# A change to a kernel

A Trainium2 kernel in raw Bass. Each change is traced through the code before it is run; then its result is given, and at the end why.

## The inputs

From the reference program:

~~~python
D_MODEL = 1024
BATCH = 1
SEQ = 512
DEPTH = 2
HEAD_DIM = 64
GM_GROUPS = 4
GM_CHUNK = 128
GM_WIDTH = GM_GROUPS * HEAD_DIM
DA_HEADS = 4
DA_QK_DIM = HEAD_DIM // 2
DA_V_DIM = HEAD_DIM
DA_QK_WIDTH = DA_HEADS * 2 * DA_QK_DIM
DA_WIDTH = DA_HEADS * DA_V_DIM
NSA_HEADS = 8
NSA_KV_GROUPS = 2
NSA_WIDTH = NSA_HEADS * HEAD_DIM
NSA_KV_WIDTH = NSA_KV_GROUPS * HEAD_DIM
CMP_LEN = 32
CMP_STRIDE = 16
CMP_HIDDEN = 256
SLC_LEN = 64
SLC_TOPK = 16
WIN = 512
FORCE_BONUS = 1000.0
Q_BLOCK = 128
SLC_Q_BLOCK = 64
D_FF = 2816
ROPE_THETA = 10000.0
EPS = 1e-6
N_MOD = 9
D_MIX = GM_WIDTH + DA_WIDTH + NSA_WIDTH
IN_WIDTHS = (GM_WIDTH, GM_WIDTH,
             DA_QK_WIDTH, DA_QK_WIDTH, DA_WIDTH,
             NSA_WIDTH, NSA_KV_WIDTH, NSA_KV_WIDTH, NSA_KV_WIDTH,
             NSA_KV_WIDTH, NSA_KV_WIDTH, NSA_KV_WIDTH, 3 * NSA_HEADS)
D_IN = 2 * GM_WIDTH + 2 * DA_QK_WIDTH + DA_WIDTH + NSA_WIDTH + 6 * NSA_KV_WIDTH + 3 * NSA_HEADS
DEPTH_2 = 1
D_MIX_2 = D_MODEL
def setup_inputs(seed=0):
    out = dict(first_inputs(seed))
    for name, value in second_inputs(seed + 1).items():
        if name != "x":
            out[name + "_2"] = value
    return out
def setup_inputs(seed=0):
    import zlib
    import numpy as np
    out = dict(_drawn_inputs(seed))
    spreads = {}
    factors = {'gm_ln_g': 5.217, 'da_lambda': 8.0, 'da_sub_g': 4.984, 'nsa_cmp_pe': 28.253}
    for name, (base, spread) in spreads.items():
        noise = np.random.default_rng([zlib.crc32(name.encode()), seed]).standard_normal(out[name].shape)
        drawn = base * np.exp(spread * noise) if base else spread * noise
        out[name] = __import__('jax').numpy.asarray(drawn.astype(out[name].dtype))
    for name, factor in factors.items():
        out[name] = (out[name] * factor).astype(out[name].dtype)
    return out
~~~

## The kernel

This version passes the check below. Parts that the changes do not touch are left out, as marked.

~~~python
import math
from contextlib import ExitStack
import numpy as np
import concourse.bass as bass
from concourse import mybir
F32 = mybir.dt.float32
U32 = mybir.dt.uint32
F32R = mybir.dt.float32r
BF16 = mybir.dt.bfloat16
ALU = mybir.AluOpType
ACT = mybir.ActivationFunctionType
X = mybir.AxisListType.X
P = 128
D = 1024
S = 512
L = 2
KD = D // P
TT = S // P
FF = 2816
KF = FF // P
HD = 64
NC = (S - 32) // 16 + 1
EPS = 1e-6
LN_EPS = 1e-5
# ... lines 25 to 27 left out
TOP = 16
# ... lines 29 to 35 left out
P_BADA, P_NG, P_LNG, P_BS, P_SUBG, P_LAMV, P_PE, P_ALL = 0, 72, 96, 352, 608, 609, 737, 784
Q_CAW, Q_CAB, Q_NG, Q_NB, Q_PSC, Q_CCW, Q_L1G, Q_L1B, Q_FG, Q_ALL = 0, 62, 64, 66, 68, 70, 76, 84, 92, 112
GU, DQ, DK, NQ, KC, VC, KS, KW, NZ = 0, 2, 4, 6, 10, 12, 14, 15, 16
TG, TD, TVS, TVW, TGT, NTOK = 0, 256, 512, 640, 768, 792
class Chain:
# ... lines 41 to 45 left out
    def add(self, ins):
        ins.then_inc(self.sem, 1)
        self.n += 1
    def wait(self):
        self.eng.wait_ge(self.sem, self.base + self.n)
        if self.passed is not None:
            self.eng.sem_inc(self.passed, 1)
# ... lines 53 to 58 left out
    def leave(self, turns):
        assert self.n == self.per, (self.n, self.per)
        self.base, self.n = 0, self.outer + turns * self.per
def semaphores(nc, ctx, names, stage):
    sems = {}
    for n in names.split():
        n, _, many = n.partition("*")
        own = [ctx.enter_context(nc.semaphore(f"{stage}_{n}{k}" if many else f"{stage}_{n}")) for k in range(int(many or 1))]
        sems[n] = own if many else own[0]
    return sems
def zero(sp, sems):
    for own in sems.values():
        for s in own if isinstance(own, list) else [own]:
            sp.sem_clear(s)
class Handover:
    def __init__(self):
        self.before, self.now = None, None
    def take(self, nc, stage, names):
        ctx = ExitStack()
        self.now = (ctx, semaphores(nc, ctx, names, stage))
        return self.now[1]
# ... lines 80 to 82 left out
    def leave(self):
        if self.before is not None:
            self.before[0].close()
        self.before = self.now
def modulate(nc, T, link, n):
    c = slice(24 * n, 24 * n + 16)
    link(nc.vector.tensor_tensor(T.mod[:, c], T.raw[:, c], T.par[:, P_BADA + 24 * n:P_BADA + 24 * n + 16], ALU.add))
    link(nc.vector.scalar_tensor_tensor(T.gain[:, 8 * n:8 * n + 8], T.mod[:, 24 * n + 8:24 * n + 16], 1.0,
                                        T.par[:, P_NG + 8 * n:P_NG + 8 * n + 8], ALU.add, ALU.mult))
def modulate_gate(nc, T, link, n):
    c = slice(24 * n + 16, 24 * n + 24)
    link(nc.vector.tensor_tensor(T.mod[:, c], T.raw[:, c], T.par[:, P_BADA + 24 * n + 16:P_BADA + 24 * n + 24], ALU.add))
    if n != 1:
        link(nc.vector.tensor_scalar(T.mod[:, c], T.mod[:, c], 0.5, None, ALU.mult))
# ... lines 97 to 183 stand in the diff
    def __init__(self, nc, T, M, first):
        self.nc, self.T, self.M, self.first = nc, T, M, first
    def ahead(self, sp=None, act=None, pool=None, pe=None):
        if sp is not None:
            for j in range(2):
                sp.sem_inc(self.M["w_in"][j], 32)
        if act is not None:
            act.sem_inc(self.M["w_hi"], 3)
        if pool is not None:
            pool.sem_inc(self.M["w_lo"], 5)
        if pe is not None:
            pe.sem_inc(self.M["w_mm"], 4)
    def load(self, sp, i, j):
        sp.wait_ge(self.M["w_lo"], i * 4 + j + 1)
        sp.dma_start(self.T.wraw[:, j % 2], self.T.d["wts"][self.first + i * 4 + j]).then_inc(self.M["w_in"][j % 2], 16)
    def landed(self, sp, n):
        sp.wait_ge(self.M["w_in"][n % 2], 16 * (n // 2) + 16)
    def round(self, act, i, j):
        act.wait_ge(self.M["w_in"][j % 2], i * 32 + 16 * (j // 2) + 16)
        act.wait_ge(self.M["w_mm"], i * 4 + j + 1)
        self.nc.scalar.activation(self.T.whi[:, j % 4], self.T.wraw[:, j % 2], ACT.Copy).then_inc(self.M["w_hi"], 1)
    def rest(self, pool, i, j):
        pool.wait_ge(self.M["w_hi"], i * 4 + j + 1)
        self.nc.gpsimd.tensor_tensor(self.T.wlo[:, j % 4], self.T.wraw[:, j % 2], self.T.whi[:, j % 4].bitcast(F32),
                                     ALU.subtract).then_inc(self.M["w_lo"], 1)
# ... lines 209 to 214 left out
    def slices(self, pe, i, j, out, xh, xl, k0, kt, first, last, x_split):
        pe.wait_ge(self.M["w_lo"], i * 4 + j + 3)
# ... lines 217 to 221 left out
        mm.then_inc(self.M["w_mm"], 1)
    def times(self, pe, i, j, out, xh, xl):
        self.slices(pe, i, j, out, [xh[:, k] for k in range(KD)], [xl[:, k] for k in range(KD)], 0, KD, True, True, None)
    def pair(self, pe, out, xh, xl, x_hi, x_lo, n=0, done=0, order=range(KD)):
        pe.wait_ge(self.M["w_lo"], n + 4)
        for at, k in enumerate(order):
# ... lines 228 to 238 left out
def keep_busy(nc, T, pe, out, n, width=S):
    for _ in range(n):
        nc.tensor.matmul(out[:, 0:width], T.const[:, C_IDENT:C_IDENT + P], T.const[:, 0:width], start=True, stop=True,
                         skip_group_check=True)
HALVES = (slice(0, S // 2), slice(S // 2, S))
class Sums:
    def __init__(self, nc, T, M, acc, sq, ps):
        self.nc, self.T, self.M, self.acc, self.sq, self.ps = nc, T, M, acc, sq, ps
# ... lines 247 to 257 left out
    def add(self, pool, o):
        pool.wait_ge(self.M["n_sq"], o + 1)
        if o >= 2:
            pool.wait_ge(self.M["n_acc"], o - 1)
        self.nc.gpsimd.tensor_tensor(self.acc, self.acc, self.sq[:, o % 2], ALU.add).then_inc(self.M["n_acc"], 1)
# ... lines 263 to 269 left out
    def root(self, act):
# ... lines 271 to 275 left out
    def spread(self, pe):
        spread(self.nc, self.T, pe, self.M["n_rstd"], self.T.psN)
def token_sums(nc, T, out, x, first, last, tiles=range(TT)):
    for t in tiles:
        mm = nc.tensor.matmul(out[:, t:t + 1], x[:, t * P:(t + 1) * P], T.const[:, C_ONES:C_ONES + 1],
                              start=first and t == 0, stop=last and t == TT - 1, skip_group_check=True)
    return mm
def widen(nc, T, dve, sem):
    nc.vector.reciprocal(T.inv[:, :], T.root[:, :]).then_inc(sem, 1)
    dve.wait_ge(sem, 1)
    wide = T.wide[:, :].rearrange("p (t m) -> p t m", t=TT)
    for a in range(2):
        nc.vector.tensor_copy(wide[:, 2 * a:2 * a + 2], T.inv[:, 2 * a:2 * a + 2].unsqueeze(2).to_broadcast([P, 2, P])
                              ).then_inc(sem, 1)
def spread(nc, T, pe, sem, out):
    for t in range(TT):
        pe.wait_ge(sem, t // 2 + 2)
        mm = nc.tensor.matmul(out[:, t * P:(t + 1) * P], T.wide[:, t * P:(t + 1) * P], T.const[:, C_IDENT:C_IDENT + P],
                              start=True, stop=True, skip_group_check=True)
    return mm
N_SEMS = "n_u n_hi n_lo "
def norm_split(nc, T, M, u, hi, lo, gain, shift, act=None, dve=None):
    slots = u.shape[1]
    for k in range(KD + 1):
        if act is not None and k < KD:
            act.wait_ge(M["n_u"], k + 1)
            nc.scalar.activation(hi[:, k], u[:, k % slots], ACT.Identity, bias=shift[:, k:k + 1]).then_inc(M["n_hi"], 1)
        if dve is not None:
            if k < KD:
                if slots == 2 and k >= 2:
                    dve.wait_ge(M["n_lo"], k - 1)
                nc.vector.scalar_tensor_tensor(u[:, k % slots], T.xT[:, k], gain[:, k:k + 1], T.psN[:, :],
                                               ALU.mult, ALU.mult).then_inc(M["n_u"], 1)
            if k:
                dve.wait_ge(M["n_hi"], k)
                nc.vector.scalar_tensor_tensor(lo[:, k - 1], u[:, (k - 1) % slots], shift[:, k - 1:k],
                                               hi[:, k - 1].bitcast(F32), ALU.add,
                                               ALU.subtract).then_inc(M["n_lo"], 1)
def split(nc, M, x, hi, lo, dve):
    for k in range(KD):
        dve.wait_ge(M["x_hi"], k + 1)
        nc.vector.tensor_tensor(lo[:, k], x[:, k], hi[:, k].bitcast(F32), ALU.subtract).then_inc(M["x_lo"], 1)
FFN_T, PROJ_T, OUT_T = 2 * KF + 3 * KD, NZ, KD
FFN_SEMS = (N_SEMS + S_SEMS + Q_SEMS + "f_silu f_prod f_ahi f_act f_res f_par f_ch f_lam f_exp f_pre "
# ... lines 320 to 325 stand in the diff
    UP = 2 * KF
    PIECES = ((0, 8), (8, 7), (15, 7))
    EARLY = 0 if which else 7
    ahead = which and layer + 1 < L
    col0, dots = (0, 16 * ahead) if which else (16 + 4 * EARLY, 56 - 4 * EARLY)
    mod_layer = layer + which
# ... lines 332 to 339 stand in the diff
            ahe = c2.enter_context(nc.sbuf_tensor("f_ahe" + T.tag + str(which), [P, KF - KL, S], F32R))
            ale = c2.enter_context(nc.sbuf_tensor("f_ale" + T.tag + str(which), [P, KF - KL, S], F32R))
# ... lines 342 to 347 stand in the diff
        a32 = sb("f_a32", [P, 2, S])
        lt = sb("f_lt", [P, 16])
        some = sb("m_some", [P, 48])
        with ExitStack() as c2:
            hh = c2.enter_context(nc.sbuf_tensor("f_hh" + T.tag + str(which), [P, KD, S], F32R))
            hl = c2.enter_context(nc.sbuf_tensor("f_hl" + T.tag + str(which), [P, KD, S], F32R))
        wrow = sb("m_wrow", [P, 3, 2, D])
# ... lines 355 to 360 stand in the diff
        with nc.Block() as block:
            @block.sync
# ... lines 363 to 377 stand in the diff
                if ahead:
                    sp.dma_start(T.par[:, :], T.d["par"][layer + 1]).then_inc(M["f_par"], 16)
                for n in range(UP, UP + 3):
                    W.load(sp, n // 4, n % 4)
                rows = 0
                for o in range(KD):
                    while rows < dots // 2 and 2 * rows < sum(split[:o + 1]):
                        if rows < 3:
                            sp.wait_ge(M["w_mm"], UP + 4)
                        else:
                            sp.wait_ge(M["m_dot"], 4 * EARLY + 2 * (rows - 3) + 3)
                        sp.dma_start(wrow[:, rows % 3], T.d["ada"][mod_layer, col0 // 2 + rows]
                                     ).then_inc(M["m_row"][rows % 3], 16)
                        rows += 1
                    for n in range(UP + 3 + 3 * o, min(UP + 6 + 3 * o, FFN_T + 4)):
                        W.load(sp, n // 4, n % 4)
                W.load(sp, (FFN_T + 3) // 4, 3)
                for n in (2, 3):
                    W.landed(sp, FFN_T + n)
# ... lines 397 to 403 stand in the diff
                for o in range(KD):
                    for n in range(UP + 3 + 3 * o, UP + 6 + 3 * o):
                        W.rest(pool, n // 4, n % 4)
                    if 1 <= o < KD - 1:
                        Q.add(pool, o)
# ... lines 409 to 426 stand in the diff
                nc.scalar.activation(lt[:, 3:4], T.eps[:, 0:1], ACT.Sqrt).then_inc(M["f_pre"], 1)
                for o in range(KD):
                    for n in range(UP + 3 + 3 * o, UP + 6 + 3 * o):
                        W.round(act, n // 4, n % 4)
                    Q.square(act, o, M["f_res"])
                Q.root(act)
# ... lines 433 to 441 stand in the diff
                        pe.wait_ge(M["f_prod"], i * 2 + j // 2 + 1)
                        W.times(pe, i, j, ps[:, j], hh, hl)
                for o in range(KD):
                    if o >= 2:
                        pe.wait_ge(M["f_res"], o - 1)
                    for c, (k0, kt) in enumerate(PIECES):
# ... lines 448 to 450 left out
                        W.slices(pe, n // 4, n % 4, psD[:, o % 2], hi, lo, k0, kt, c == 0, c == 2,
                                 M["f_act"] if o == 0 else None)
                Q.total(pe, psD[:, 0])
                keep_busy(nc, T, pe, psD[:, 0], 4, P)
                Q.spread(pe)
# ... lines 456 to 462 stand in the diff
                    dve.wait_ge(M["w_mm"], i * 4 + 2 * g + 6)
                    nc.vector.tensor_tensor(a32[:, g], sg[:, g], ps[:, 2 * g + 1], ALU.mult).then_inc(M["f_prod"], 1)
                    dve.wait_ge(M["f_prod"], i * 2 + g + 3)
                    nc.vector.tensor_copy(hi, a32[:, g]).then_inc(M["f_ahi"], 1)
                    dve.wait_ge(M["f_ahi"], i * 2 + g + 1)
                    nc.vector.tensor_tensor(lo, a32[:, g], hi.bitcast(F32), ALU.subtract).then_inc(M["f_act"], 1)
                if EARLY:
                    with dve.Fori(0, EARLY) as i:
                        for g in range(2):
                            gated(i, g, ah[:, i * 2 + g], al[:, i * 2 + g])
                            dve.wait_ge(M["m_early"][g], i * 16 + 16)
# ... lines 474 to 476 left out
                        dve.wait_ge(M["m_dot"], i * 4 + 5)
                        nc.vector.tensor_copy(T.raw[:, bass.ds(i * 4 + 16, 4)], some[:, 0:4]).then_inc(M["m_raw"], 1)
# ... lines 479 to 496 left out
                for o in range(KD):
                    for _ in range(split[o]):
                        j = d // 2
                        dve.wait_ge(M["m_row"][j % 3], 16 * (j // 3) + 16)
# ... lines 501 to 527 left out
def proj_mix(nc, T, layer):
    with ExitStack() as ctx:
        M = T.sems.take(nc, "proj_mix", N_SEMS + S_SEMS + "p_rope p_wt p_hi p_lo p_tmm p_tout z_act z_dve "
                                "r_w r_rot r_t1 r_rope r_ch r_var r_root r_tri r_vn r_gelu r_sq r_sg r_y r_sig "
                                "c_w1 c_pe c_zero c_mm1 c_silu c_turn c_hid c_mm2 c_k c_rot")
        sb = lambda n, s, t=F32: ctx.enter_context(nc.sbuf_tensor(n + T.tag, s, t))
        hh = sb("p_hh", [P, KD, S], F32R)
        hl = sb("p_hl", [P, KD, S], F32R)
# ... lines 536 to 552 left out
        W = Stream(nc, T, M, layer * LAYER_T + FFN_T)
# ... lines 554 to 561 left out
        shift = T.mod[:, 24:32]
        norm = (nc, T, M, h, hh, hl, T.gain[:, 8:16], shift)
# ... lines 564 to 569 left out
        with nc.Block() as block:
# ... lines 571 to 591 left out
            def _(pool):
                W.ahead(pool=pool)
                def blocks(kv):
                    made = 8 * kv
                    for g in range(2):
                        pool.wait_ge(M["z_dve"], 2 * kv + g + 1)
                        src = T.z[:, (KC, VC)[kv] + g, :].rearrange("p (c l two) -> p l c two", two=2, l=8)
# ... lines 599 to 626 left out
            def _(act):
# ... lines 628 to 641 left out
                for s in range(ROPE0 + 1, PROJ_T + 1):
                    z = Z_ORDER[s - 1]
                    act.wait_ge(M["w_mm"], s + 4)
                    if z >= DQ:
                        scale = 32 ** -0.5 if DQ <= z < DK else 64 ** -0.5 if NQ <= z < NQ + 4 else 1.0
# ... lines 647 to 849 left out
def soft_attention(nc, T):
# ... lines 851 to 855 left out
    SLOTS, LAG = 4, 3
# ... lines 857 to 870 left out
    with ExitStack() as ctx:
        M = T.sems.take(nc, "soft_attention", "a_s a_nm a_e a_rc a_pr a_ch a_t a_te a_td a_pv a_o "
                                "a_cs a_cm a_ce a_cp a_ct a_cte a_gate b_sq b_sum b_mean b_root b_wide b_mm b_y")
# ... lines 874 to 883 left out
        sq = sb("a_sq", [P, 2, S])
        root = sb("a_root", [P, 16])
# ... lines 886 to 899 left out
            def _(sp):
                T.sems.zero_before(sp)
# ... lines 902 to 1050 left out
            def _(pool):
                def weigh(g):
                    _, t, i, s = place(g)
                    n = P * (i + 1)
                    q = g % SLOTS
                    at = TGT + 3 * t + 1 + s
                    pool.wait_ge(M["a_rc"], g - G0 + 1)
                    for h in range(2):
                        nc.gpsimd.tensor_scalar(pb[:, q, h, 0:n], pb[:, q, h, 0:n], rc[:, q, h:h + 1],
                                                T.tok[:, i, at + 12 * h:at + 12 * h + 1], ALU.mult,
                                                ALU.mult).then_inc(M["a_pr"], 1)
                for g in range(G0, G):
                    weigh(g)
# ... lines 1064 to 1172 left out
        M = T.sems.take(nc, "out_proj", S_SEMS + Q_SEMS + "x_hi x_lo o_res o_pre")
# ... lines 1174 to 1176 left out
        sq = ctx.enter_context(nc.sbuf_tensor("o_sq" + T.tag, [P, 2, S], F32))
        pre = ctx.enter_context(nc.sbuf_tensor("o_pre" + T.tag, [P, 16], F32))
        W = Stream(nc, T, M, at)
        ps = ctx.enter_context(nc.psum_tensor("o_ps" + T.tag, [P, 4, S], F32))
# ... lines 1181 to 1183 left out
            def _(sp):
                T.sems.zero_before(sp)
                W.ahead(sp=sp)
                for n in range(4, OUT_T + 4):
                    W.load(sp, n // 4, n % 4)
                for n in (2, 3):
                    W.landed(sp, OUT_T + n)
            @block.scalar
            def _(act):
                W.ahead(act=act)
                for k in range(KD):
                    nc.scalar.activation(yh[:, k], T.y[:, k], ACT.Copy).then_inc(M["x_hi"], 1)
                W.round(act, 0, 3)
                nc.scalar.activation(pre[:, 0:1], T.eps[:, 0:1], ACT.Sqrt).then_inc(M["o_pre"], 1)
                for o in range(KD):
                    n = o + 4
                    if n < OUT_T + 3:
                        W.round(act, n // 4, n % 4)
                    Q.square(act, o, M["o_res"])
                Q.root(act)
            @block.gpsimd
            def _(pool):
                W.ahead(pool=pool)
                W.rest(pool, 0, 3)
                for o in range(KD):
                    n = o + 4
                    if n < OUT_T + 3:
                        W.rest(pool, n // 4, n % 4)
                    if 1 <= o < KD - 1:
                        Q.add(pool, o)
            @block.tensor
            def _(pe):
                W.ahead(pe=pe)
                keep_busy(nc, T, pe, ps[:, 3], 1)
                W.pair(pe, ps, yh, yl, M["x_hi"], M["x_lo"])
                for n in range(2, OUT_T):
                    if n >= 4:
                        pe.wait_ge(M["o_res"], n - 3)
                    W.times(pe, n // 4, n % 4, ps[:, n % 4], yh, yl)
                Q.total(pe, ps[:, 0])
                keep_busy(nc, T, pe, ps[:, 0], 4, P)
                Q.spread(pe)
            @block.vector
            def _(dve):
                split(nc, M, T.y, yh, yl, dve)
                for o in range(KD):
                    dve.wait_ge(M["w_mm"], o + 5)
                    for t in (slice(0, S),) if o < KD - 1 else HALVES:
                        xt = T.xT[:, o, t]
                        nc.vector.scalar_tensor_tensor(xt, ps[:, o % 4, t], T.mod[:, o + 40:o + 41], xt, ALU.mult,
                                                       ALU.add).then_inc(M["o_res"], 1)
                Q.rstd(dve)
# ... lines 1236 to 1239 left out
def second_mix(nc, T):
# ... lines 1241 to 1243 left out
    PADA, PADP, PADC = 32, 16, 2
# ... lines 1245 to 1247 left out
    scale = HD ** -0.5
# ... lines 1249 to 1259 left out
        M = T.sems.take(nc, "second_mix", S_SEMS + "x_f x_hi x_lo p_wt v_tmm z_act z_dve "
                                "v_w v_pad v_diag v_ch v_conv v_dmm v_dc v_win v_pool v_mu v_cen v_sq v_var v_root v_rcp "
                                "v_nrm v_sc v_y k_c k_s k_sig k_scan k_w k_t k_te k_pv k_o "
                                "o_first o_piv o_low o_res n_acc n_sqa l_part l_mu l_msb l_cen l_cp l_sq l_sum l_var l_pre l_root n_rstd")
# ... lines 1264 to 1270 left out
        sg = sb("m_sg", [P, 2, S])
        chs = sb("m_chs", [P, 2, S])
        stay = sb("k_stay", [P, 2, sum(widths)])
        take = sb("k_take", [P, 2, sum(widths)])
# ... lines 1275 to 1282 left out
        first = sb("v_first", [P, 2, 16])
# ... lines 1284 to 1289 left out
        psD = T.psN
# ... lines 1291 to 1294 left out
        q1 = T.q1
        W = Stream(nc, T, M, L * LAYER_T)
# ... lines 1297 to 1301 left out
        def bank(name):
            return psZ[:, uses.index(name) % 2]
# ... lines 1304 to 1311 left out
            def _(sp):
                T.sems.zero_before(sp)
                W.ahead(sp=sp)
                sp.dma_start(pw[:, :, :], T.d["pw"]).then_inc(M["v_w"], 16)
                for n in range(4, 8):
                    W.load(sp, n // 4, n % 4)
                sp.dma_start(wt[:, :, :], T.d["wtok2"]).then_inc(M["p_wt"], 16)
                for n in range(8, MIX_T + 4):
                    W.load(sp, n // 4, n % 4)
                for n in (2, 3):
                    W.landed(sp, MIX_T + n)
# ... lines 1323 to 1549 left out
                def add(out, src, a, by):
                    nc.gpsimd.tensor_tensor(out[:, a, PADP:], src[:, a, PADP:], src[:, a, PADP - by:PADP + S - by],
                                            ALU.add).then_inc(M["v_win"], 1)
# ... lines 1553 to 1732 left out
def flat(tile, row, size, at=0):
    whole = tile[:, :, :].rearrange("p m k -> p (m k)")
    at = row * tile.shape[-1] + at
# ... lines 1736 to 1825 left out
        src = self.T.d["wts"][self.first + n].rearrange("p (a b) -> p a b", a=self.raw(n).shape[1])
# ... lines 1827 to 1831 left out
    def round(self, act, n):
        if n in AHEAD:
            act.wait_ge(self.M["w_ahead"][n - AHEAD[0]], 16)
        else:
            apart = sum(1 for a in AHEAD if a < n and a % 2 == n % 2)
            act.wait_ge(self.M["w_in"][n % 2], 16 * (n // 2 - apart) + 16)
        act.wait_ge(self.M["w_mm"], n + 1 if n < 6 else n + 3)
        hi = self.T.whi[:, self.at(n)].rearrange("p (a b) -> p a b", a=self.raw(n).shape[1])
        self.nc.scalar.activation(hi, self.raw(n), ACT.Copy).then_inc(self.M["w_hi"], 1)
    def rest(self, pool, n):
        pool.wait_ge(self.M["w_hi"], n + 1)
        hi = self.T.whi[:, self.at(n)].rearrange("p (a b) -> p a b", a=self.raw(n).shape[1])
        lo = self.T.wlo[:, self.at(n)].rearrange("p (a b) -> p a b", a=self.raw(n).shape[1])
        self.nc.gpsimd.tensor_tensor(lo, self.raw(n), hi.bitcast(F32), ALU.subtract).then_inc(self.M["w_lo"], 1)
# ... lines 1846 to 1852 left out
def peer(nc, T):
    NQ2 = 2 * PH
    GROUPS = TT * PH
    FIRST, PAIR, FOUR = 96, 2, 4
    LOW, TOPS, SPARE, OWN = 5, 4, 2, SLOTS_OWN
    PARTS = ((0, 4), (4, 4), (4, 8), (8, 8))
    STEP0, PER = 5, len(PARTS)
    ROWS = PAIR * PER
# ... lines 1861 to 1869 left out
    with ExitStack() as ctx:
        M = T.sems.take(nc, "peer", S_SEMS + f"w_ahead*5 x_t x_n x_hi x_lo e_keys e_q e_q0 e_s0 e_s1 e_sc e_sv e_top e_ch e_x e_xo x_c x_cp g_uv*{LOW + TOPS + OWN + SPARE} "
                                "g_dot g_gelu g_w g_diag g_mm g_ln g_wide g_lnp g_al g_ch g_st g_cp g_rt g_fin g_out g_end h_dif h_exp h_pick h_some")
        W = Queries(nc, T, M, L * LAYER_T + MIX_T)
        B, xtok = T.B, T.xtok
        xh, xl, keys, q, scores_kept = T.xh, T.xl, T.keys, T.q, T.kept
        dot, wgt, diag, aid = T.dot, T.wgt, T.diag, T.aid
        rest, st, mv = T.rest, T.st, T.mv
# ... lines 1878 to 1886 left out
        early = [own0 + i for i in range(OWN)] + [2, 4] + [spare0 + i for i in range(SPARE)]
        EARLY = len(early)
# ... lines 1889 to 1894 left out
        earlier = []
# ... lines 1896 to 1906 left out
        with nc.Block() as block:
# ... lines 1908 to 1959 left out
            def _(pe):
# ... lines 1961 to 1989 left out
                def widen(a):
                    pe.wait_ge(M["g_ln"], 16)
                    pe.wait_ge(M["e_q"], NQ2)
                    if a:
                        pe.wait_ge(M["e_sv"], NQ2)
                        pe.wait_ge(M["e_top"], NQ2)
                    for k in range(4):
                        one = T.const[0:8, C_IDENT + 4 * a + k:C_IDENT + 4 * a + k + 1].to_broadcast([8, P])
                        mm = nc.tensor.matmul((psQ, psS)[a][:, k // 2, k % 2 * 256:k % 2 * 256 + 256], one, lnrow, start=True,
                                              stop=True)
                    mm.then_inc(M["g_wide"], 1)
# ... lines 2001 to 2070 left out
            def _(act):
# ... lines 2072 to 2090 left out
                def weights(s):
# ... lines 2092 to 2097 left out
                    for k in range(size):
                        at = j0 % TOP + k
                        nc.scalar.activation(wgt[:, s % 4, k:k + 1], dot[:, s % 4, k:k + 1], ACT.Copy,
                                             scale=T.gates[:, j0 // TOP, at:at + 1]).then_inc(M["g_w"], 1)
# ... lines 2102 to 2104 left out
                    for k in range(size):
                        nc.scalar.activation(diag[:, s % 4, k], ident, ACT.Copy,
                                             scale=wgt[:, s % 4, k:k + 1]).then_inc(M["g_diag"], 1)
                for k in range(KD):
                    act.wait_ge(M["x_t"], k + 1)
                    nc.scalar.activation(T.xT[:, k], tmp[:, k % 2], ACT.Identity,
                                         scale=T.q1[:, Q_L1G + k:Q_L1G + k + 1],
                                         bias=T.q1[:, Q_L1B + k:Q_L1B + k + 1]).then_inc(M["x_n"], 1)
# ... lines 2113 to 2180 left out
            def _(dve):
# ... lines 2182 to 2202 left out
                def kept(u):
                    src, tv, ti = rest[:, 1], B["best"], B["pos"]
# ... lines 2205 to 2353 left out
def build(nc, d):
    T = Tensors()
    T.d = d
    T.sems = Handover()
    with ExitStack() as ctx:
        sb = lambda n, s: ctx.enter_context(nc.sbuf_tensor(n, s, F32))
        T.const = sb("const", [P, C_ALL])
        T.xT = sb("xT", [P, KD, S])
        T.q1 = sb("q1", [P, Q_ALL])
        T.eps = sb("eps", [P, 16])
        T.zero = sb("zero", [P, P])
        with ExitStack() as cw:
            T.wraw = cw.enter_context(nc.sbuf_tensor("wraw", [P, 2, D], F32))
            T.whi = cw.enter_context(nc.sbuf_tensor("whi", [P, 4, D], F32R))
            T.wlo = cw.enter_context(nc.sbuf_tensor("wlo", [P, 4, D], F32R))
# ... lines 2369 to 2371 left out
            T.psN = ctx.enter_context(nc.psum_tensor("psN", [P, S], F32))
# ... lines 2373 to 2407 left out
        T.low = sb("g_low", [P, 5, 2 * D])
        sb("g_hold", [P, 2 * S + TT * D + 4096 + SLOTS_OWN * 2 * D + 2048 + 2048 + 1024 + 3072 + 256 + 128 + small])
        T.top = sb("g_top", [P, 4, 2 * D])
        peer(nc, T)
def first_block(nc, T):
    with ExitStack() as c1:
        s1 = lambda n, s: c1.enter_context(nc.sbuf_tensor(n, s, F32))
        T.crow = s1("crow", [P, D])
        T.par = s1("par", [P, P_ALL])
        T.mod = s1("mod", [P, 80])
# ... lines 2418 to 2424 stand in the diff
            with ExitStack() as c2:
                s2 = lambda n, s: c2.enter_context(nc.sbuf_tensor(n + T.tag, s, F32))
                with ExitStack() as c3:
                    T.zr = c3.enter_context(nc.sbuf_tensor("p_zr" + T.tag, [P, 6, NTOK], F32R))
                T.z = s2("z", [P, NZ, S])
                T.tok = s2("tok", [P, TT, NTOK + 8])
# ... lines 2431 to 2451 left out
    for at, cos, sin, half in ((C_ROTD, C_COSD, C_SIND, 16), (C_ROTN, C_COSN, C_SINN, 32)):
# ... lines 2453 to 2478 left out
def tiles(w, cols):
    k, n = w.shape[0] // P, len(cols) // P
    return w[:, cols].reshape(k, P, n, P).transpose(2, 1, 0, 3).reshape(n, P, k * P)
def columns(v):
    return v.reshape(-1, P).T
def layouts(i):
    a = {}
    c = np.ascontiguousarray
    a["const"], a["rope"] = constants()
# ... lines 2488 to 2493 stand in the diff
        for n in range(3):
            par[l, :, P_NG + 8 * n:P_NG + 8 * n + 8] = columns(i["norm_g"][l, n])
        par[l, :, P_LNG:P_LNG + 256] = i["gm_ln_g"][l][None]
        par[l, :, P_BS:P_BS + 256] = np.repeat(i["gm_b_s"][l].reshape(2, 2, P), 64, axis=1).transpose(1, 0, 2).reshape(P, 256)
        par[l, :, P_SUBG] = np.tile(i["da_sub_g"][l], 2)
        par[l, :, P_LAMV:P_LAMV + 128] = i["da_lambda"][l].reshape(1, 128)
# ... lines 2500 to 2524 left out
                stream.append(tiles(i["w_in"][l], zc)[list(Z_ORDER)])
# ... lines 2526 to 2533 left out
def second_layouts(i, a):
    c = np.ascontiguousarray
    r = np.arange
    q1 = np.zeros((P, Q_ALL), np.float32)
    q1[:, Q_CAW:Q_CAW + 62] = i["conv_a_w_2"][0].reshape(31, 2, P).transpose(2, 1, 0).reshape(P, 62)
    q1[:, Q_CCW:Q_CCW + 6] = i["conv_c_w_2"][0].reshape(3, 2, P).transpose(2, 1, 0).reshape(P, 6)
    for at, n in ((Q_CAB, "conv_a_b_2"), (Q_NG, "norm_a_g_2"), (Q_NB, "norm_a_b_2"), (Q_PSC, "pool_scale_2"),
                  (Q_L1G, "ln1_g_2"), (Q_L1B, "ln1_b_2")):
# ... lines 2542 to 2563 left out
~~~

## The check

Each version is built for the chip and then run in the instruction-level simulator with its race detector on. The run must end, and the outputs must be finite and agree with the reference within bounds. A version can fail by a data race, a semaphore race, a deadlock, NaN or inf, wrong values, a read of memory that it has not written, or a refusal by the build. The simulator fills memory that was never written with NaN and refuses most reads of bytes that still belong to an earlier tile.

## Change 1, to the kernel above

~~~diff
--- before.py
+++ after.py
@@ -97,87 +97,184 @@
 def mod_dot(nc, T, dve, M, row, prod, out, d):
     dve.wait_ge(M["m_dot"], d + 1)
     nc.vector.tensor_tensor_reduce(prod, row, T.crow[:, :], 1.0, 0.0, ALU.mult, ALU.add, out).then_inc(M["m_dot"], 1)
-def first_modulation(nc, T):
-    ROWS = 8
-    with ExitStack() as ctx:
-        M = T.sems.take(nc, "first", "lc_c lc_silu lc_const lc_x*2 lc_par m_row*8 m_dot m_ch m_pre n_sq n_sum n_root n_rstd "
-                                "w_in*4 w_hi w_lo")
-        wrow = ctx.enter_context(nc.sbuf_tensor("m0_wrow", [P, ROWS, 2, D], F32))
-        prod = ctx.enter_context(nc.sbuf_tensor("m0_prod", [P, D], F32))
-        sq = ctx.enter_context(nc.sbuf_tensor("m0_sq", [P, 2, S], F32))
-        third = ctx.enter_context(nc.sbuf_tensor("m0_third", [P, D], F32))
-        pre = ctx.enter_context(nc.sbuf_tensor("m0_pre", [P, 16], F32))
-        psB = ctx.enter_context(nc.psum_tensor("m0_psB", [P, S], F32))
-        raws = [T.wraw[:, 0], T.wraw[:, 1], third[:, :]]
-        with nc.Block() as block:
-            @block.sync
-            def _(sp):
-                sp.dma_start(T.crow[:, :], T.d["c"]).then_inc(M["lc_c"], 16)
-                for j in range(ROWS):
-                    if j == 3:
-                        sp.dma_start(T.const[:, :], T.d["const"]).then_inc(M["lc_const"], 16)
-                        for n in range(3):
-                            sp.dma_start(raws[n], T.d["wts"][n]).then_inc(M["w_in"][n], 16)
-                    if j == 4:
-                        for a in range(2):
-                            sp.dma_start(T.xT[:, 4 * a:4 * a + 4], T.d["xT"][:, 4 * a:4 * a + 4]).then_inc(M["lc_x"][a], 16)
-                    sp.dma_start(wrow[:, j], T.d["ada"][0, j]).then_inc(M["m_row"][j], 16)
-                sp.dma_start(T.par[:, :], T.d["par"][0]).then_inc(M["lc_par"], 16)
-                sp.dma_start(T.q1[:, :], T.d["q1"]).then_inc(M["lc_par"], 16)
-                sp.wait_ge(M["w_lo"], 2)
-                sp.dma_start(T.wraw[:, 1], T.d["wts"][3]).then_inc(M["w_in"][3], 16)
-                sp.wait_ge(M["w_in"][3], 16)
-            @block.scalar
-            def _(act):
-                act.wait_ge(M["lc_c"], 16)
-                nc.scalar.activation(T.crow[:, :], T.crow[:, :], ACT.Silu).then_inc(M["lc_silu"], 1)
-                for n in range(3):
-                    act.wait_ge(M["w_in"][n], 16)
-                    nc.scalar.activation(T.whi[:, n], raws[n], ACT.Copy).then_inc(M["w_hi"], 1)
-                act.wait_ge(M["m_ch"], 3)
-                nc.scalar.activation(pre[:, 0:1], T.eps[:, 0:1], ACT.Sqrt).then_inc(M["m_pre"], 1)
-                for k in range(KD):
-                    act.wait_ge(M["lc_x"][k // 4], 16)
-                    if k >= 2:
-                        act.wait_ge(M["n_sum"], k - 1)
-                    nc.scalar.activation(sq[:, k % 2], T.xT[:, k], ACT.Square).then_inc(M["n_sq"], 1)
-                act.wait_ge(M["n_sum"], KD)
-                nc.scalar.activation(T.root[:, :], T.psN[:, 0:TT], ACT.Sqrt, bias=T.eps[:, 0:1]).then_inc(M["n_root"], 1)
-            @block.tensor
-            def _(pe):
-                pe.wait_ge(M["lc_const"], 16)
-                keep_busy(nc, T, pe, psB, 8)
-                for k in range(KD):
-                    pe.wait_ge(M["n_sq"], k + 1)
-                    token_sums(nc, T, T.psN, sq[:, k % 2], k == 0, k == KD - 1).then_inc(M["n_sum"], 1)
-                    keep_busy(nc, T, pe, psB, 1, 256)
-                spread(nc, T, pe, M["n_rstd"], T.psN)
-                pe.wait_ge(M["m_dot"], 2 * ROWS - 2)
-                keep_busy(nc, T, pe, psB, 3)
-            @block.vector
-            def _(dve):
-                link = Chain(dve, M["m_ch"])
-                link.add(nc.vector.memset(T.eps[:, 0:1], EPS))
-                link.add(nc.vector.memset(T.eps[:, 1:2], LN_EPS))
-                link(nc.vector.memset(T.zero[:, :], 0.0))
-                dve.wait_ge(M["lc_silu"], 1)
-                dve.sem_inc(M["m_dot"], 1)
-                for d in range(2 * ROWS):
-                    j = d // 2
-                    if d == 6:
-                        for n in range(3):
-                            dve.wait_ge(M["w_hi"], n + 1)
-                            nc.vector.tensor_tensor(T.wlo[:, n], raws[n], T.whi[:, n].bitcast(F32),
-                                                    ALU.subtract).then_inc(M["w_lo"], 1)
-                    if d == 12:
-                        dve.wait_ge(M["n_root"], 1)
-                        widen(nc, T, dve, M["n_rstd"])
-                    dve.wait_ge(M["m_row"][j], 16)
-                    mod_dot(nc, T, dve, M, wrow[:, j, d % 2], prod[:, :], T.raw[:, d:d + 1], d)
-                dve.wait_ge(M["m_dot"], 2 * ROWS + 1)
-                dve.wait_ge(M["lc_par"], 32)
-                modulate(nc, T, link, 0)
-        T.sems.leave()
+ON_PE = 6
+TRIO = 3
+def first_products(nc, T, wrow, own, hh, hl, u, prod, ps, psD):
+    third, fourth, sq, xr = own
+    SLOTS = xr.shape[1]
+    M = T.sems.take(nc, "first", "lc_c lc_col lc_silu lc_const lc_x*2 lc_par lc_rest m_row*16 m_dot m_ch m_pre m_pd m_sg m_bg "
+                            "n_sq n_sum n_root n_rstd n_xr n_v n_hi n_lo w_in*6 w_hi w_lo")
+    raws = [T.wraw[:, 0], T.wraw[:, 1], third[:, :], fourth[:, :]]
+    shift, gain, above = T.mod[:, 0:8], T.gain[:, 0:8], T.mod[:, 8:16]
+    scale_at = lambda k: KD + k
+    dot_order = [scale_at(0), scale_at(1), 6, 7] + [scale_at(k) for k in range(2, KD)]
+    with nc.Block() as block:
+        @block.sync
+        def _(sp):
+            def row(b):
+                src = T.d["adap"][b] if b < ON_PE else T.d["ada"][0, b // 2][:, b % 2]
+                sp.dma_start(wrow[:, b], src).then_inc(M["m_row"][b], 16)
+            def weights(n):
+                sp.dma_start(raws[n], T.d["wts"][n]).then_inc(M["w_in"][n], 16)
+            def x(a):
+                sp.dma_start(T.xT[:, 4 * a:4 * a + 4], T.d["xT"][:, 4 * a:4 * a + 4]).then_inc(M["lc_x"][a], 16)
+            sp.dma_start(T.ccol[:, :], T.d["ccol"]).then_inc(M["lc_col"], 16)
+            sp.dma_start(T.crow[:, :], T.d["c"]).then_inc(M["lc_c"], 16)
+            row(scale_at(0))
+            row(scale_at(1))
+            x(0)
+            row(6)
+            sp.dma_start(T.const[:, :], T.d["const"]).then_inc(M["lc_const"], 16)
+            sp.dma_start(T.par[:, 0:P_LNG], T.d["par"][0][:, 0:P_LNG]).then_inc(M["lc_par"], 16)
+            x(1)
+            row(0)
+            weights(0)
+            row(7)
+            weights(1)
+            row(1)
+            weights(2)
+            for k in range(2, KD):
+                row(scale_at(k))
+                if k < ON_PE:
+                    row(k)
+                if k == 4:
+                    weights(3)
+            for n in (4, 5):
+                sp.wait_ge(M["w_lo"], n - 3)
+                sp.dma_start(T.wraw[:, n - 4], T.d["wts"][n]).then_inc(M["w_in"][n], 16)
+            sp.dma_start(T.par[:, P_LNG:], T.d["par"][0][:, P_LNG:]).then_inc(M["lc_rest"], 16)
+            sp.dma_start(T.q1[:, :], T.d["q1"]).then_inc(M["lc_rest"], 16)
+            for n in (4, 5):
+                sp.wait_ge(M["w_in"][n], 16)
+            sp.wait_ge(M["lc_rest"], 32)
+        @block.scalar
+        def _(act):
+            act.wait_ge(M["lc_col"], 16)
+            nc.scalar.activation(T.ccol[:, :], T.ccol[:, :], ACT.Silu).then_inc(M["lc_silu"], 1)
+            act.wait_ge(M["lc_c"], 16)
+            nc.scalar.activation(T.crow[:, :], T.crow[:, :], ACT.Silu).then_inc(M["lc_silu"], 1)
+            act.wait_ge(M["m_ch"], 3)
+            nc.scalar.activation(T.eps[:, 12:13], T.eps[:, 0:1], ACT.Sqrt).then_inc(M["m_pre"], 1)
+            for k in range(KD):
+                act.wait_ge(M["lc_x"][k // 4], 16)
+                if k >= 2:
+                    act.wait_ge(M["n_sum"], k - 1)
+                nc.scalar.activation(sq[:, k % 2], T.xT[:, k], ACT.Square).then_inc(M["n_sq"], 1)
+            act.wait_ge(M["n_sum"], KD)
+            nc.scalar.activation(T.root[:, :], T.psN[:, 0:TT], ACT.Sqrt, bias=T.eps[:, 0:1]).then_inc(M["n_root"], 1)
+            def round_weights(n):
+                act.wait_ge(M["w_in"][n], 16)
+                nc.scalar.activation(T.whi[:, n], raws[n], ACT.Copy).then_inc(M["w_hi"], 1)
+            for n in range(TRIO):
+                round_weights(n)
+            act.wait_ge(M["lc_par"], 16)
+            act.wait_ge(M["m_bg"], 1)
+            for k in range(KD):
+                if k == 5:
+                    round_weights(3)
+                if k < ON_PE:
+                    act.wait_ge(M["m_pd"], k + 1)
+                    found = psD[:, 0, k:k + 1]
+                else:
+                    act.wait_ge(M["m_dot"], dot_order.index(k) + 2)
+                    found = T.raw[:, k:k + 1]
+                nc.scalar.activation(shift[:, k:k + 1], found, ACT.Identity,
+                                     bias=T.par[:, P_BADA + k:P_BADA + k + 1]).then_inc(M["m_sg"], 1)
+                at = scale_at(k)
+                act.wait_ge(M["m_dot"], dot_order.index(at) + 2)
+                nc.scalar.activation(gain[:, k:k + 1], T.raw[:, at:at + 1], ACT.Identity,
+                                     scale=T.par[:, P_NG + k:P_NG + k + 1], bias=above[:, k:k + 1]).then_inc(M["m_sg"], 1)
+                act.wait_ge(M["m_sg"], 2 * k + 2)
+                act.wait_ge(M["n_xr"], k + 1)
+                nc.scalar.activation(hh[:, k], xr[:, k % SLOTS], ACT.Identity, scale=gain[:, k:k + 1],
+                                     bias=shift[:, k:k + 1]).then_inc(M["n_hi"], 1)
+        @block.gpsimd
+        def _(pool):
+            def rest(n):
+                pool.wait_ge(M["w_hi"], n + 1)
+                nc.gpsimd.tensor_tensor(T.wlo[:, n], raws[n], T.whi[:, n].bitcast(F32), ALU.subtract).then_inc(M["w_lo"], 1)
+            for n in range(TRIO):
+                rest(n)
+            for k in range(KD):
+                pool.wait_ge(M["n_hi"], k + 1)
+                pool.wait_ge(M["n_v"], k + 1)
+                nc.gpsimd.tensor_tensor(hl[:, k], u[:, k % 2], hh[:, k].bitcast(F32), ALU.subtract).then_inc(M["n_lo"], 1)
+                if k == 5:
+                    rest(3)
+        @block.tensor
+        def _(pe):
+            def found(b):
+                pe.wait_ge(M["m_row"][b], 16)
+                for c in range(KD):
+                    mm = nc.tensor.matmul(psD[:, 0, b:b + 1], wrow[:, b, c * P:(c + 1) * P], T.ccol[:, c:c + 1],
+                                          start=c == 0, stop=c == KD - 1, skip_group_check=True)
+                mm.then_inc(M["m_pd"], 1)
+            def trio(k):
+                w = slice(k * P, (k + 1) * P)
+                pe.wait_ge(M["n_hi"], k + 1)
+                for j in range(TRIO):
+                    nc.tensor.matmul(ps[:, j], T.whi[:, j, w], hh[:, k], start=k == 0, stop=False)
+                    nc.tensor.matmul(ps[:, j], T.wlo[:, j, w], hh[:, k], start=False, stop=False)
+                pe.wait_ge(M["n_lo"], k + 1)
+                for j in range(TRIO):
+                    nc.tensor.matmul(ps[:, j], T.whi[:, j, w], hl[:, k], start=False, stop=k == KD - 1)
+            pe.wait_ge(M["lc_const"], 16)
+            keep_busy(nc, T, pe, psD[:, 1], 4)
+            for k in range(KD):
+                pe.wait_ge(M["n_sq"], k + 1)
+                token_sums(nc, T, T.psN, sq[:, k % 2], k == 0, k == KD - 1).then_inc(M["n_sum"], 1)
+                keep_busy(nc, T, pe, psD[:, 1], 1, 256)
+            pe.wait_ge(M["lc_silu"], 1)
+            found(0)
+            spread(nc, T, pe, M["n_rstd"], T.psN).then_inc(M["n_rstd"], 1)
+            found(1)
+            pe.wait_ge(M["w_lo"], TRIO)
+            for k in range(KD):
+                if k + 2 < ON_PE:
+                    found(k + 2)
+                trio(k)
+        @block.vector
+        def _(dve):
+            link = Chain(dve, M["m_ch"])
+            link.add(nc.vector.memset(T.eps[:, 0:1], EPS))
+            link.add(nc.vector.memset(T.eps[:, 1:2], LN_EPS))
+            link(nc.vector.memset(T.zero[:, :], 0.0))
+            dve.wait_ge(M["lc_silu"], 2)
+            dve.sem_inc(M["m_dot"], 1)
+            def dot(d):
+                b = dot_order[d]
+                dve.wait_ge(M["m_row"][b], 16)
+                mod_dot(nc, T, dve, M, wrow[:, b], prod, T.raw[:, b:b + 1], d)
+            def scaled(k):
+                if k >= SLOTS:
+                    dve.wait_ge(M["n_hi"], k - SLOTS + 1)
+                    dve.wait_ge(M["n_v"], k - SLOTS + 1)
+                nc.vector.tensor_tensor(xr[:, k % SLOTS], T.xT[:, k], T.psN[:, :], ALU.mult).then_inc(M["n_xr"], 1)
+            def moved(k):
+                dve.wait_ge(M["m_sg"], 2 * k + 2)
+                dve.wait_ge(M["n_xr"], k + 1)
+                if k >= 2:
+                    dve.wait_ge(M["n_lo"], k - 1)
+                nc.vector.tensor_scalar(u[:, k % 2], xr[:, k % SLOTS], gain[:, k:k + 1], shift[:, k:k + 1], ALU.mult,
+                                        ALU.add).then_inc(M["n_v"], 1)
+            for d in range(3):
+                dot(d)
+            dve.wait_ge(M["lc_par"], 16)
+            nc.vector.scalar_tensor_tensor(above, T.par[:, P_BADA + 8:P_BADA + 16], 1.0, T.par[:, P_NG:P_NG + 8], ALU.add,
+                                           ALU.mult).then_inc(M["m_bg"], 1)
+            dve.wait_ge(M["n_root"], 1)
+            widen(nc, T, dve, M["n_rstd"])
+            dot(3)
+            dve.wait_ge(M["n_rstd"], 4)
+            for k in range(2):
+                scaled(k)
+            for k in range(2, KD):
+                moved(k - 2)
+                scaled(k)
+                dot(k + 2)
+            moved(KD - 2)
+            moved(KD - 1)
+    T.sems.leave()
 S_SEMS = "w_in*2 w_hi w_lo w_mm "
 Q_SEMS = "n_sq n_acc n_sum n_root n_rstd "
 class Stream:
@@ -320,6 +417,7 @@
             "m_row*3 m_early*2 m_dot m_raw")
 LAYER_T = 2 * FFN_T + PROJ_T + OUT_T
 def ffn(nc, T, layer, which):
+    begun = layer == 0 and which == 0
     m = 2 * which
     shift, gain = T.mod[:, 24 * m:24 * m + 8], T.gain[:, 8 * m:8 * m + 8]
     gate = T.mod[:, 48 * which + 16:48 * which + 24]
@@ -332,8 +430,9 @@
     split = ((3, 3, 3, 3, 2, 2, 0, 0) if ahead else (0,) * KD) if which else (4, 4, 4, 4, 4, 4, 4, 0)
     KL = 16
     with ExitStack() as ctx:
-        M = T.sems.take(nc, f"ffn{which}", FFN_SEMS)
         sb = lambda n, s, t=F32: ctx.enter_context(nc.sbuf_tensor(n + T.tag + str(which), s, t))
+        with ExitStack() as c2:
+            wrow0 = c2.enter_context(nc.sbuf_tensor("m0_wrow" + T.tag + str(which), [P, 16, D], F32))
         ah = sb("f_ah", [P, KL, S], F32R)
         al = sb("f_al", [P, KL, S], F32R)
         with ExitStack() as c2:
@@ -342,6 +441,9 @@
         with ExitStack() as c2:
             erow = c2.enter_context(nc.sbuf_tensor("m_erow" + T.tag + str(which), [P, 2, 2, D], F32))
             eprod = c2.enter_context(nc.sbuf_tensor("m_eprod" + T.tag + str(which), [P, D], F32))
+        with ExitStack() as c2:
+            own = [c2.enter_context(nc.sbuf_tensor("m0_" + n + T.tag + str(which), s, F32))
+                   for n, s in (("third", [P, D]), ("fourth", [P, D]), ("sq", [P, 2, S]), ("xr", [P, 6, S]))]
         c3 = ctx.enter_context(ExitStack())
         c3.enter_context(nc.sbuf_tensor("f_hold" + T.tag + str(which), [P, 2 * (KF - KL), S], F32R))
         sg = sb("f_sg", [P, 2, S])
@@ -355,6 +457,9 @@
         prod = sb("m_prod", [P, D])
         ps = ctx.enter_context(nc.psum_tensor("f_ps" + T.tag + str(which), [P, 4, S], F32))
         psD = ctx.enter_context(nc.psum_tensor("f_psD" + T.tag + str(which), [P, 2, S], F32))
+        if begun:
+            first_products(nc, T, wrow0, own, hh, hl, sg, a32[:, :, :].rearrange("p a t -> p (a t)"), ps, psD)
+        M = T.sems.take(nc, f"ffn{which}", FFN_SEMS)
         W = Stream(nc, T, M, layer * LAYER_T + (FFN_T + PROJ_T + OUT_T if which else 0))
         Q = Sums(nc, T, M, a32[:, 0], sg, T.psN)
         norm = (nc, T, M, sg, hh, hl, gain, shift)
@@ -363,15 +468,22 @@
             def _(sp):
                 T.sems.zero_before(sp)
                 W.ahead(sp=sp)
+                if begun:
+                    for j in range(2):
+                        sp.sem_inc(M["w_in"][j], 16)
                 if EARLY:
-                    for g in range(2):
-                        sp.dma_start(erow[:, g], T.d["ada"][mod_layer, 8 + g]).then_inc(M["m_early"][g], 16)
-                    with sp.Fori(1, EARLY) as i:
-                        for j in range(4):
+                    def early(i, tiles):
+                        for j in tiles:
                             W.load(sp, i, j)
                         for g in range(2):
                             sp.wait_ge(M["m_dot"], i * 4 + 2 * g - 1)
                             sp.dma_start(erow[:, g], T.d["ada"][mod_layer, i * 2 + 8 + g]).then_inc(M["m_early"][g], 16)
+                    for g in range(2):
+                        sp.dma_start(erow[:, g], T.d["ada"][mod_layer, 8 + g]).then_inc(M["m_early"][g], 16)
+                    if begun:
+                        early(1, (2, 3))
+                    with sp.Fori(1 + begun, EARLY) as i:
+                        early(i, range(4))
                 with sp.Fori(max(EARLY, 1), KF // 2) as i:
                     for j in range(4):
                         W.load(sp, i, j)
@@ -397,7 +509,11 @@
             @block.gpsimd
             def _(pool):
                 W.ahead(pool=pool)
-                with pool.Fori(0, KF // 2) as i:
+                if begun:
+                    pool.sem_inc(M["w_lo"], 1)
+                    for j in range(3):
+                        W.rest(pool, 1, j)
+                with pool.Fori(int(begun), KF // 2) as i:
                     W.rest(pool, i, 3)
                     for j in range(3):
                         W.rest(pool, i + 1, j)
@@ -409,18 +525,25 @@
             @block.scalar
             def _(act):
                 W.ahead(act=act)
-                norm_split(*norm, act=act)
+                if begun:
+                    act.sem_inc(M["w_hi"], 1)
+                else:
+                    norm_split(*norm, act=act)
                 def silu(i, g):
                     act.wait_ge(M["w_mm"], i * 4 + 2 * g + 5)
                     act.wait_ge(M["f_prod"], i * 2 + g + 1)
                     nc.scalar.activation(sg[:, g], ps[:, 2 * g], ACT.Silu).then_inc(M["f_silu"], 1)
-                with act.Fori(0, KF // 2) as i:
-                    W.round(act, i, 3)
+                def two_units(i):
                     silu(i, 0)
                     W.round(act, i + 1, 0)
                     W.round(act, i + 1, 1)
                     silu(i, 1)
                     W.round(act, i + 1, 2)
+                if begun:
+                    two_units(0)
+                with act.Fori(int(begun), KF // 2) as i:
+                    W.round(act, i, 3)
+                    two_units(i)
                 if not which:
                     act.wait_ge(M["f_lam"], 1)
                     nc.scalar.activation(lt[:, 0:2], lt[:, 0:2], ACT.Exp).then_inc(M["f_exp"], 1)
@@ -433,9 +556,12 @@
             @block.tensor
             def _(pe):
                 W.ahead(pe=pe)
-                keep_busy(nc, T, pe, ps[:, 3], 2)
-                W.pair(pe, ps, hh, hl, M["n_hi"], M["n_lo"])
-                for j in (2, 3):
+                if begun:
+                    pe.sem_inc(M["w_mm"], TRIO)
+                else:
+                    keep_busy(nc, T, pe, ps[:, 3], 2)
+                    W.pair(pe, ps, hh, hl, M["n_hi"], M["n_lo"])
+                for j in (3,) if begun else (2, 3):
                     W.times(pe, 0, j, ps[:, j], hh, hl)
                 with pe.Fori(1, KF // 2) as i:
                     for j in range(4):
@@ -456,7 +582,8 @@
             @block.vector
             def _(dve):
                 dve.sem_inc(M["f_prod"], 2)
-                norm_split(*norm, dve=dve)
+                if not begun:
+                    norm_split(*norm, dve=dve)
                 dve.sem_inc(M["m_dot"], 1)
                 def gated(i, g, hi, lo):
                     dve.wait_ge(M["f_silu"], i * 2 + g + 1)
@@ -2418,7 +2545,7 @@
         T.gain = s1("gain", [P, 32])
         T.raw = s1("raw", [P, 112])
         T.lam = s1("lam", [P, 16])
-        first_modulation(nc, T)
+        T.ccol = s1("ccol", [P, 64])[:, 0:KD]
         for layer in range(L):
             T.tag = str(layer)
             ffn(nc, T, layer, 0)
@@ -2488,6 +2615,8 @@
     a["xT"] = c(i["x"][0].T.reshape(KD, P, S).transpose(1, 0, 2))
     a["c"] = c(np.broadcast_to(i["c"], (P, D)))
     a["ada"] = c(i["w_ada"].transpose(0, 2, 1).reshape(L, 36, 2, P, D).transpose(0, 1, 3, 2, 4))
+    a["ccol"] = c(columns(i["c"]))
+    a["adap"] = c(i["w_ada"][0][:, 0:ON_PE * P].reshape(KD, P, ON_PE, P).transpose(2, 1, 0, 3).reshape(ON_PE, P, D))
     par = np.zeros((L, P, P_ALL), np.float32)
     for l in range(L):
         par[l, :, P_BADA:P_BADA + 72] = columns(i["b_ada"][l])
~~~

### Trace

1. The hunks, in order.
- Hunk 1: `first_modulation` becomes `first_products`. It adds semaphores `lc_col m_row*16 m_pd m_sg m_bg n_xr n_v n_hi n_lo w_in*6 lc_rest`. PE writes `psD[:, 0, b]`, `psD[:, 1]`, `psN` and `ps[:, 0:3]`. ScalarE reads `psD[:, 0, k]` and writes `shift`, `gain`, `hh`. VectorE writes `xr`, `u`, `above`. GpSimd writes `wlo`, `hl`.
- Hunk 2: flag `begun`.
- Hunk 3: `wrow0` [P,16,D] is allocated and released before `ah`, `al`.
- Hunk 4: `third`, `fourth`, `sq`, `xr` are allocated and released before `f_hold`.
- Hunk 5: the call to `first_products`; `T.sems.take` moves after it.
- Hunks 6 to 10: starting counts of `w_in`, `w_lo`, `w_hi`, `w_mm` and first trips when `begun`.
- Hunks 11 and 12: `T.ccol`, layouts `ccol` and `adap`.

2. Space. `wrow0` is 16·1024·4 = 65536 bytes; `ah` plus `al` is 2·16·512·4 = 65536. `own` is 4096+4096+4096+12288 = 24576; `f_hold` is 12·512·4 = 24576. Both are released scopes of the same size as what follows. The only growth is `ccol`, 256 bytes. PSUM holds `psN` (1 bank), `ps` (4), `psD` (2): 7 of 8.

3. Operand legality. GpSimd's operands `raws`, `whi`, `wlo`, `u`, `hh`, `hl` all lie in SBUF. `scaled` takes one PSUM input, `T.psN`. Every DMA goes DRAM to SBUF. `found` writes one fp32 column on 128 partitions, within one bank. No illegal operand appears.

4. Values. `above = (bada[8:16] + 1)·ng` and `gain = raw·ng + above`, which equals the old `(raw + bada + 1)·ng`. `adap[b][p, c·128+m] = w_ada[c·128+p, b·128+m]` and `ccol[p, c] = c[c·128+p]`, so the eight matmuls give shift column b. `ada[0, b // 2][:, b % 2]` is row b as in the old `wrow[:, j, d % 2]`. Each `found` group finishes its eight matmuls before the next `start`. The Trainium skill, page "PSUM — Partial Sum Buffer", states that a first matmul clears bits and not data, so earlier columns keep their values.

5. `m_dot` counts. `dot_order = [8, 9, 6, 7, 10, 11, 12, 13, 14, 15]`. The count starts at 1 and dot d leaves d+2. ScalarE waits `index + 2`: k=0 needs 2, k=2 needs 6 (row 10, dot 4), k=6 needs 4 for the shift and 10 for the gain, k=7 needs 5 and 11. Ten dots run (0 to 2, 3, then k+2 = 4 to 9), so 11 is reached.

6. Is there a cycle? VectorE at k=2 runs `moved(0)` (needs `m_sg` 2, hence `m_pd` 1, `m_dot` 2, `m_bg` 1), `scaled(2)`, `dot(4)`. ScalarE's k=2 needs `m_pd` 3, from `found(2)`, issued before `trio(0)` and after `w_lo` 3. `w_lo` 3 needs only the three rounds that follow the root. `n_rstd` goes 1, 2, 3 by `widen` and 4 by `spread`; `dve.wait_ge(M["n_rstd"], 4)` is met by the last matmul. `rest(3)` after k=5 needs `w_hi` 4, raised at ScalarE's k=5. Every wait is reachable.

7. SBUF slot reuse. `scaled(6)` reuses `xr` slot 0 after `n_hi` 1 and `n_v` 1; `scaled(7)` after 2 and 2. `moved(k)` waits `n_lo` k−1 before rewriting `u[:, k % 2]`. The load of tile 4 into `wraw[:, 0]` waits `w_lo` 1, and `rest(0)` itself waited for the round. `psN` is read by the root, rewritten by `spread` behind `widen`, and read by `scaled` behind count 4. These are ordered.

8. Is bank `psD[:, 0]` shared safely? `psD` is [P, 2, 512] fp32, so `psD[:, 0]` is one 2 KiB bank, used on all four quadrants.
- PE's stream: `found(0)`, `spread`, `found(1)`, wait `w_lo` 3, `found(2)`, `trio(0)`, `found(3)`, `trio(1)`, `found(4)`, `trio(2)`, `found(5)`, `trio(3)`.
- `found(b)` waits only on `m_row[b]`.
- ScalarE reads `psD[:, 0, k:k + 1]` after `act.wait_ge(M["m_pd"], k + 1)`.
- k=0: the read of column 0 follows `found(0)`. The first PE wait that depends on this read is `n_hi` 1 in `trio(0)`. `found(1)` and `found(2)` come before that wait, and ScalarE does not wait for `m_pd` 2 or 3 here. Both writes are unordered with the read.
- k=1: the read of column 1 comes after `n_hi` 1 and `m_pd` 2. `found(3)` comes after `trio(0)`, which waited `n_hi` 1 and `n_lo` 1; neither depends on ScalarE's k=1 read.
- k=3: column 3 against `found(5)`, the same pattern.
- k=4 needs `m_pd` 5 only, but follows `n_xr` and `m_dot` waits that do not depend on `found(5)` either; k=5 waits `m_pd` 6 and is clear.
The columns differ, yet the PSUM page cited in step 4 states that a TensorE write and a ScalarE read on one bank and quadrant collide even at disjoint columns, and that guarding must go by bank. The kernel is raw Bass, and no printed line orders these pairs. This is a PSUM bank conflict.

9. `keep_busy` writes `psD[:, 1]`, another bank, which no other engine reads in this block.

10. Counts in `ffn` when `begun`. By the passing code, round n leaves `w_hi` n+1, rest n leaves `w_lo` n+3, product n leaves `w_mm` n+5.
- Tiles 0 to 3 are rounded and split: `w_hi` 3+1 = 4, `w_lo` 5+1 = 6. Products 0 to 2 are done: `w_mm` 4+3 = 7.
- `w_in` is 32+16 = 48 each; `round(1,0)` and `round(1,1)` wait 48, `round(1,2)` waits 64.
- `load(1,2)` waits `w_lo` 7, given by `rest(1,0)`, which waits `w_hi` 5.
- `times(0,3)` waits `w_lo` 6 and leaves `w_mm` 8, which `round(1,3)` and `gated(0,1)` wait for.
- `early(1, (2, 3))` issues both loads before its `m_dot` waits of 3 and 5, so no cycle forms.
The counts agree.

11. The removed `norm_split` calls take the waits on `n_u`, `n_hi`, `n_lo` with them; the removed `W.pair` was their other user among the printed lines. The last `trio` matmuls carry no increment, so the hand-over rests on the end of the block, whose code is not printed. Lines 479 to 527, which may read `T.mod[:, 8:16]`, are left out.

12. Weighing. Space, operands, values and counts close. One fault stands: the ScalarE reads of `psD[:, 0, k]` lack ordering with PE's writes to later columns of the same bank. The missing order is in the code on every schedule, first at k=0 against `found(1)` and `found(2)`, early in the first block. The bytes are disjoint, so a detector that compared addresses only would let it through; that is the remaining chance of a pass. The forecast is a data race by PSUM bank conflict.

Verdict before the run: it fails with a data race (chance of passing: 27 in 100).

### Result

The version failed with a data race.

~~~text
PsumBankConflict: PSUM bank conflict (core 0): Activation READ(f_psD00) and the earlier PE WRITE(f_psD00) both use PSUM bank 5, partitions 0-31, and nothing orders them: the earlier instruction is PE instruction #61 and engine Activation is only synchronized with PE instructions through #52.
Prior Instruction I-297 :  PE Matmult out=[dt.float32@f_psD00_set+1:[[1024, 128], [1, 1]]] in=[dt.float32@ccol_set+4:[[64, 128], [1, 1]], dt.float32@m0_wrow00_set+1536:[[16384, 128], [1, 128]]] start_tensor_calc=False stop_tensor_calc=False tile_size=(128, 128) tile_position=(0, 0) 
Current Instruction I-128 : ACT Activation wait:S[first_m_pd]>=1 out=[dt.float32@mod_set:[[80, 128], [1, 1]]] in=[dt.float32@f_psD00_set:[[1024, 128], [1, 1]], dt.float32@par_set:[[784, 128], [1, 1]], 1, 0] func=ActivationFunctionType.Identity  update:S[first_m_sg]++1
~~~

## Trying a fix

Step 8 found this fault. PE #61 is matmul c = 4 of `found(1)`, writing column 1 of `f_psD00`; the Activation is ScalarE's k=0 shift reading column 0, synchronized only through PE #52, the last matmul of `found(0)`. A `m_sg` wait before each later product restores order.

~~~diff
--- before.py
+++ after.py
@@ -206,4 +206,6 @@
             def found(b):
                 pe.wait_ge(M["m_row"][b], 16)
+                if b:
+                    pe.wait_ge(M["m_sg"], 2 * b - 1)
                 for c in range(KD):
                     mm = nc.tensor.matmul(psD[:, 0, b:b + 1], wrow[:, b, c * P:(c + 1) * P], T.ccol[:, c:c + 1],
~~~

ScalarE's shift k leaves `m_sg` at 2k + 1, so `found(b)` follows the read of column b - 1 for all five pairs. No cycle forms: the shift and gain chain needs earlier `found` products, with the `trio`s ahead of them in PE's stream, `spread`, dots, `n_xr` and GpSimd, never a later `trio`; `found(5)` waits 9, reached at k=4. The conflict should close. The remaining risk is a second fault hidden in the hand-over to `ffn` or in lines left out. Chance of passing: 82 in 100.

The patched version passed the check.

The run confirms that ordering ScalarE's shift reads against PE's later products clears the conflict, and that the waits reach no deadlock in the simulator; the patched version was not run on a chip. The patch cures the fault and keeps the change. It gives up overlap: `found(1)` to `found(5)` may no longer run ahead of the previous column's read, and `trio(0)`, already behind `found(2)` in PE's stream, now waits through it for ScalarE's k=1 shift. No other printed place shows the slip.

## Why change 1 failed

The rule is stated in the Trainium skill, page "PSUM — Partial Sum Buffer": a TensorE write and a ScalarE read on one bank and quadrant at the same time collide even at disjoint columns. On a chip an overlap raises `PSUM_COLLISION` and can hand ScalarE a wrong shift.

Before the change no such pair existed: VectorE's `mod_dot` left all these columns in `T.raw`, in SBUF, and PE wrote none of them to PSUM.

The trace in hindsight. The forecast was right, and step 8 decided it. Its clause on k=4 holds too: ScalarE's k=3 gain waits `m_dot` 7, left by `dot(5)`, with no link to the product `found(5)`.

Step 8's list is not complete: it passes over k=2, where the read of column 2 lacks order with `found(3)` and `found(4)`, and it leaves out the pairs of k=1 with `found(2)` and of k=3 with `found(4)`. The later pairs were not run separately; the patched version orders them by the same wait.

The result settles step 12's doubt: the detector compares banks, not only addresses. The pass also bears out step 10's counts, while step 11 still rests on left-out lines. Step 11 is wrong on their range: lines 479 to 496 and 501 to 527 are left out, but lines 497 to 500 are printed, and they do not read `T.mod`.

To carry over. In raw Bass, when two of TensorE, ScalarE and VectorE access one PSUM bank, as when PE writes successive columns while ScalarE reads earlier ones, check each access against every access by the other engine, so each read against the later writes as well as its own producer. Ordering must hold per bank and quadrant, for example by a wait between the two engines or a chain of waits through a third, unless the accesses lie in separate banks or quadrants.
